# A change to a kernel

A Trainium2 kernel in raw Bass. Each change is traced through the code before it is run; then its result is given, and at the end why.

## The inputs

From the reference program:

~~~python
D_MODEL = 1024
BATCH = 1
SEQ = 1024
DEPTH = 1
DEC_BATCH = 8
DEC_SEQ = 8
PAST_LEN = 4096
PAGE_SIZE = 128
HEAD_DIM = 64
N_HEADS_SB = D_MODEL // (2 * HEAD_DIM)
N_HEADS_DIL = D_MODEL // (2 * HEAD_DIM)
SB_WIDTH = N_HEADS_SB * HEAD_DIM
DIL_WIDTH = N_HEADS_DIL * HEAD_DIM
MIX_WIDTH = SB_WIDTH + DIL_WIDTH
D_FF = 4 * D_MODEL
DILATED_PATTERNS = ((128, 1), (512, 4), (2048, 16))
MAX_WINDOW = 2048
Q_BLOCK = 128
SUB_BLOCK = 128
NUM_BUCKETS = 32
MAX_DISTANCE = MAX_WINDOW
RMS_EPS = 1e-6
SB_BIAS_INIT = -5.0
POOL_NUM = 5
POOL_DEN = 4
kernel_name = 'hymba_stickbreak_dilated_decoder_step'
_drawn_inputs = setup_inputs
def setup_inputs(seed: int = 0) -> dict:
    key = jax.random.key(seed)
    ks = jax.random.split(key, 20)
    f32 = jnp.float32
    n_pages = PAST_LEN // PAGE_SIZE
    n_pool = (POOL_NUM * DEC_BATCH * n_pages + POOL_DEN - 1) // POOL_DEN
    win_buf = min(MAX_WINDOW, PAST_LEN)
    nrm = lambda k, shape, s=1.0: jax.random.normal(k, shape, f32) * s
    page_table = jax.random.permutation(ks[6], n_pool)[:DEC_BATCH * n_pages]
    page_table = page_table.reshape(DEC_BATCH, n_pages).astype(jnp.int32)
    return {
        'x_prompt': nrm(ks[0], (BATCH, SEQ, D_MODEL)),
        'x_sample': nrm(ks[1], (DEC_BATCH, DEC_SEQ, D_MODEL)),
        'cache_sb_k': nrm(ks[2], (DEPTH, n_pool, PAGE_SIZE, N_HEADS_SB, HEAD_DIM)),
        'cache_sb_v': nrm(ks[3], (DEPTH, n_pool, PAGE_SIZE, N_HEADS_SB, HEAD_DIM)),
        'cache_win_k': nrm(ks[4], (DEPTH, DEC_BATCH, win_buf, N_HEADS_DIL, HEAD_DIM)),
        'cache_win_v': nrm(ks[5], (DEPTH, DEC_BATCH, win_buf, N_HEADS_DIL, HEAD_DIM)),
        'page_table': page_table,
        'rel_bias': nrm(ks[7], (NUM_BUCKETS, N_HEADS_DIL), 0.3),
        'g_attn': 1.0 + nrm(ks[8], (DEPTH, D_MODEL), 0.02),
        'w_in': nrm(ks[9], (DEPTH, D_MODEL, 3 * SB_WIDTH + 3 * DIL_WIDTH), D_MODEL ** -0.5),
        'sb_bias': SB_BIAS_INIT + nrm(ks[17], (DEPTH, N_HEADS_SB), 0.3),
        'g_out_sb': 1.0 + nrm(ks[10], (DEPTH, SB_WIDTH), 0.02),
        'g_out_dil': 1.0 + nrm(ks[11], (DEPTH, DIL_WIDTH), 0.02),
        'w_out': nrm(ks[12], (DEPTH, MIX_WIDTH, D_MODEL), MIX_WIDTH ** -0.5),
        'g_mlp': 1.0 + nrm(ks[13], (DEPTH, D_MODEL), 0.02),
        'w_up': nrm(ks[14], (DEPTH, D_MODEL, D_FF), D_MODEL ** -0.5),
        'w_down': nrm(ks[15], (DEPTH, D_FF, D_MODEL), D_FF ** -0.5),
        'g_final': 1.0 + nrm(ks[16], (D_MODEL,), 0.02),
    }
def setup_inputs(seed=0):
    import zlib
    import numpy as np
    out = dict(_drawn_inputs(seed))
    spreads = {}
    factors = {'g_out_sb': 5.032, 'g_out_dil': 5.141, 'g_mlp': 3.597, 'g_final': 2.848}
    for name, (base, spread) in spreads.items():
        noise = np.random.default_rng([zlib.crc32(name.encode()), seed]).standard_normal(out[name].shape)
        drawn = base * np.exp(spread * noise) if base else spread * noise
        out[name] = jnp.asarray(drawn.astype(out[name].dtype))
    for name, factor in factors.items():
        out[name] = (out[name] * factor).astype(out[name].dtype)
    return out
~~~

## The kernel

This version passes the check below. Parts that the changes do not touch are left out, as marked.

~~~python
from contextlib import ExitStack
import concourse.bass as bass
from concourse import mybir
F32 = mybir.dt.float32
F32R = mybir.dt.float32r
BF16 = mybir.dt.bfloat16
I32 = mybir.dt.int32
ALU = mybir.AluOpType
ACT = mybir.ActivationFunctionType
AX_X = mybir.AxisListType.X
ds = bass.ds
P = 128
D_MODEL = 1024
KC = D_MODEL // P
SEQ = 1024
B, TS = 8, 8
NS = B * TS
T = SEQ + NS
HEADS, HD = 8, 64
W = HEADS * HD
PAIRS = HEADS // 2
D_FF = 4 * D_MODEL
WIN = 2048
# ... lines 24 to 28 left out
LD = DIST0 + P
NB = 4
BW = T // NB
def load_tokens(nc, cx, x_prompt, x_sample, ident, xT):
    half = KC // 2
    tiles = [(t * P, P) for t in range(QT)] + [(SEQ, NS)]
    with ExitStack() as st:
# ... lines 36 to 39 left out
        with nc.Block() as block:
            @block.sync
            def _(sp):
                for t, (t0, n) in enumerate(tiles):
                    if t >= 2:
                        sp.wait_ge(loaded[t % 2], 16 * (t // 2))
                    src = x_prompt[0, t0:t0 + n, :] if n == P else x_sample.rearrange("b t d -> (b t) d")
                    sp.dma_start(xin[0:n, t, :], src).then_inc(loaded[t % 2], 16)
            @block.tensor
            def _(pe):
# ... lines 50 to 64 left out
            def _(dve):
                out_of_psum(dve, dve.tensor_copy, left_out, 0)
            @block.scalar
            def _(act):
                out_of_psum(act, lambda dst, src: act.activation(dst, src, ACT.Copy), right_out, half)
def in_banks(x):
    return x.rearrange("p (b n) -> p b n", n=BW)
class Norm:
    def __init__(self, nc, cx, st, tag, src, gain, ones, groups, sq, total, hi, lo, load=None):
        self.nc, self.cx, self.src, self.gain, self.ones, self.groups = nc, cx, src, gain, ones, groups
        self.per = KC // groups
        self.sq, self.total, self.hi, self.lo, self.load_from = sq, total, hi, lo, load
        self.root = st.enter_context(nc.sbuf_tensor(f"{tag}_root", [P, groups, T], F32))
        self.fetched = [cx.sem(f"{tag}_fetched{i}") for i in range(KC // 2)] if load is not None else None
        self.squared, self.added, self.summed = (cx.sem(f"{tag}_squared"), cx.sem(f"{tag}_added"),
                                                 cx.sem(f"{tag}_summed"))
        self.rooted, self.inverted, self.normed = (cx.sem(f"{tag}_rooted"), cx.sem(f"{tag}_inverted"),
                                                   cx.sem(f"{tag}_normed"))
        self.hi_done, self.lo_done = cx.sem(f"{tag}_hi_done"), cx.sem(f"{tag}_lo_done")
    def sync(self, sp):
        if self.load_from is not None:
            rows = self.load_from.rearrange("(c p) t -> p c t", p=P)
            for i in range(KC // 2):
                sp.dma_start(self.src[:, 2 * i:2 * i + 2, :], rows[:, 2 * i:2 * i + 2, :]).then_inc(self.fetched[i], 16)
    def scalar(self, act):
        spare = 0
        for c in range(KC):
            if self.load_from is not None and c % 2 == 0:
                act.wait_ge(self.fetched[c // 2], 16)
            out = self.root[:, c // self.per, :]
            if c % self.per:
                if spare >= 2:
                    act.wait_ge(self.added, spare - 1)
                out = self.sq[:, spare % 2, :]
                spare += 1
            act.activation(out, self.src[:, c, :], ACT.Square).then_inc(self.squared, 1)
        for g in range(self.groups):
            act.wait_ge(self.summed, g + 1)
            act.activation(in_banks(self.root[:, g, :]), self.total[:, g, :, 0:BW], ACT.Sqrt, bias=self.cx.eps[:, 0:1],
                           scale=1.0 / (self.per * P)).then_inc(self.rooted, 1)
        for c in range(KC):
            act.wait_ge(self.normed, c + 1)
            act.activation(self.hi[:, c, :], self.sq[:, c % 2, :], ACT.Copy).then_inc(self.hi_done, 1)
    def tensor(self, pe):
        for g in range(self.groups):
            pe.wait_ge(self.added, (g + 1) * (self.per - 1))
            for b in range(NB):
                last = pe.matmul(self.total[:, g, b, 0:BW], self.ones[:, :], self.root[:, g, b * BW:(b + 1) * BW],
                                 start=True, stop=True)
            last.then_inc(self.summed, 1)
    def vector(self, dve):
        spare = 0
        for c in range(KC):
            if c % self.per:
                dve.wait_ge(self.squared, c + 1)
                if spare:
                    dve.wait_ge(self.added, spare)
                x = self.root[:, c // self.per, :]
                dve.tensor_tensor(x, x, self.sq[:, spare % 2, :], ALU.add).then_inc(self.added, 1)
                spare += 1
        for g in range(self.groups):
            dve.wait_ge(self.rooted, g + 1)
            dve.reciprocal(self.root[:, g, :], self.root[:, g, :]).then_inc(self.inverted, 1)
        def low(c):
            dve.wait_ge(self.hi_done, c + 1)
            dve.tensor_tensor(self.lo[:, c, :], self.sq[:, c % 2, :], self.hi[:, c, :].bitcast(F32),
                              ALU.subtract).then_inc(self.lo_done, 1)
        for c in range(KC):
            if c % self.per == 0:
                dve.wait_ge(self.inverted, c // self.per + 1)
            if c >= 2:
                dve.wait_ge(self.lo_done, c - 1)
            dve.scalar_tensor_tensor(out=self.sq[:, c % 2, :], in0=self.src[:, c, :], scalar=self.gain[:, c:c + 1],
                                     in1=self.root[:, c // self.per, :], op0=ALU.mult,
                                     op1=ALU.mult).then_inc(self.normed, 1)
            if c >= 1:
                low(c - 1)
        low(KC - 1)
def split_first(pool, ring):
    for s in range(2):
        pool.wait_ge(ring.fetched[s], 16)
        pool.tensor_copy(ring.hi[:, s, :], ring.raw[:, s, :]).then_inc(ring.hi_done, 1)
        pool.wait_ge(ring.hi_done, s + 1)
        pool.tensor_tensor(out=ring.lo[:, s, :], in0=ring.raw[:, s, :], in1=ring.hi[:, s, :].bitcast(F32),
                           op=ALU.subtract).then_inc(ring.lo_done, 1)
class WeightRing:
    def __init__(self, nc, cx, st, tag):
        self.raw = st.enter_context(nc.sbuf_tensor(f"{tag}_raw", [P, 2, 2048], F32))
        self.hi = st.enter_context(nc.sbuf_tensor(f"{tag}_w_hi", [P, 2, 2048], F32R))
        self.lo = st.enter_context(nc.sbuf_tensor(f"{tag}_w_lo", [P, 2, 2048], F32R))
        self.fetched = [cx.sem(f"{tag}_fetched{s}") for s in range(2)]
        self.hi_done, self.lo_done = cx.sem(f"{tag}_hi_done"), cx.sem(f"{tag}_lo_done")
def as_chunks(w, s, k):
    return w[:, s, :].rearrange("p (k n) -> p k n", k=k)
def split_products(pe, out, w_hi, w_lo, x_hi, x_lo, k, kn, w_cols):
    for part, (w, x) in enumerate(((w_hi, x_hi), (w_hi, x_lo), (w_lo, x_hi))):
        for b in range(NB):
# ... lines 162 to 176 stand in the diff
                def fetch(i, s):
                    col = i * 2 * PW + s * PW
                    col = col if isinstance(i, int) else sp.snap(col)
                    if not (isinstance(i, int) and i == 0):
                        sp.wait_ge(ring.lo_done, i * 2 + s - 1)
                    sp.dma_start(as_chunks(ring.raw, s, KC), weights[:, ds(col, PW)].rearrange(
                        "(c p) n -> p c n", p=P)).then_inc(ring.fetched[s], 16)
                def turn(i, more):
                    for s in range(2):
                        if more:
                            fetch(i + 1, s)
                        if store is not None:
                            for c in range(2):
                                row = i * 4 * P + (s * 2 + c) * P
                                row = row if isinstance(i, int) else sp.snap(row)
# ... lines 192 to 198 stand in the diff
                turn(turns - 1, False)
                if store is not None:
                    for c in range(2):
# ... lines 202 to 213 stand in the diff
                split_first(pool, ring)
                with pool.Fori(0, turns - 1) as i:
                    for s in range(2):
                        pool.wait_ge(ring.hi_done, i * 2 + s + 3)
                        pool.tensor_tensor(out=ring.lo[:, s, :], in0=ring.raw[:, s, :],
# ... lines 219 to 257 stand in the diff
    OC = KC
    turns = D_FF // G
    with ExitStack() as st:
        ring = WeightRing(nc, cx, st, "mlp")
        act_h = st.enter_context(nc.sbuf_tensor("mlp_h", [P, 2, T], F32))
        h_hi = st.enter_context(nc.sbuf_tensor("mlp_h_hi", [P, GC, T], F32R))
        h_lo = st.enter_context(nc.sbuf_tensor("mlp_h_lo", [P, GC, T], F32R))
        acc = st.enter_context(nc.psum_tensor("mlp_acc", [P, 2, NB, 512], F32))
        norm = Norm(nc, cx, st, "mlp_norm", sq=act_h, total=acc, hi=hi, lo=lo, **norm_args)
        up_done, down_done = cx.sem("mlp_up_done"), cx.sem("mlp_down_done")
        relu_done, square_done, h_hi_done, h_lo_done = (cx.sem("mlp_relu_done"), cx.sem("mlp_square_done"),
                                                        cx.sem("mlp_h_hi_done"), cx.sem("mlp_h_lo_done"))
        added = cx.sem("mlp_added")
        with nc.Block() as block:
            @block.sync
            def _(sp):
                def fetch(i, n):
                    s = n % 2
                    if n < 2:
                        col = i * G + n * (G // 2)
                        col = col if isinstance(i, int) else sp.snap(col)
                        src = w_up[:, ds(col, G // 2)].rearrange("(k p) n -> p k n", p=P)
                        dst = as_chunks(ring.raw, s, KC)
                    else:
                        row = i * G if isinstance(i, int) else sp.snap(i * G)
                        src = w_down[ds(row, G), (n - 2) * 512:(n - 1) * 512].rearrange("(k p) n -> p k n", p=P)
                        dst = as_chunks(ring.raw, s, GC)
                    if n >= 2 or not (isinstance(i, int) and i == 0):
                        sp.wait_ge(ring.lo_done, i * 4 + n - 1)
                    sp.dma_start(dst, src).then_inc(ring.fetched[s], 16)
                for n in range(4):
                    fetch(0, n)
                with sp.Fori(1, turns) as i:
# ... lines 291 to 293 left out
            def _(pool):
                rows = WIN - TS
                def low(i, n):
                    pool.wait_ge(ring.hi_done, i * 4 + n + 1)
                    pool.tensor_tensor(out=ring.lo[:, n % 2, :], in0=ring.raw[:, n % 2, :],
                                       in1=ring.hi[:, n % 2, :].bitcast(F32), op=ALU.subtract).then_inc(ring.lo_done, 1)
                def move(i, n):
                    src, dst = caches[n // 2]
                    r0 = (n % 2) * (rows // 2)
                    pool.dma_start(
                        dst[0, ds(i, 1), r0:r0 + rows // 2, :, :].rearrange("o (a r) h d -> (o a) (r h d)", a=15),
                        src[0, ds(i, 1), r0 + TS:r0 + TS + rows // 2, :, :].rearrange(
                            "o (a r) h d -> (o a) (r h d)", a=15)).then_inc(moved, 16)
                split_first(pool, ring)
# ... lines 308 to 311 left out
                with pool.Fori(1, turns) as i:
# ... lines 313 to 315 left out
                pool.wait_ge(moved, turns * 64)
            @block.scalar
            def _(act):
                norm.scalar(act)
                act.wait_ge(ring.lo_done, 2)
                def split_piece(i, n):
                    s = n % 2
                    act.wait_ge(ring.fetched[s], i * 32 + (n // 2) * 16 + 16)
# ... lines 324 to 327 left out
                    act.activation(ring.hi[:, s, :], ring.raw[:, s, :], ACT.Copy).then_inc(ring.hi_done, 1)
                def hidden(i, c):
# ... lines 330 to 332 left out
                    act.activation(in_banks(act_h[:, s, :]), acc[:, s, :, 0:BW], ACT.Relu).then_inc(relu_done, 1)
                    act.wait_ge(relu_done, i * GC + c + 3)
                    act.activation(act_h[:, s, :], act_h[:, s, :], ACT.Square).then_inc(square_done, 1)
# ... lines 336 to 338 left out
                    act.activation(h_hi[:, c, :], act_h[:, s, :], ACT.Copy).then_inc(h_hi_done, 1)
                def turn(i):
                    if not isinstance(i, int):
                        split_piece(i, 0)
                        split_piece(i, 1)
                    hidden(i, 0)
                    hidden(i, 1)
                    split_piece(i, 2)
                    hidden(i, 2)
                    hidden(i, 3)
                    split_piece(i, 3)
# ... lines 350 to 353 left out
            def _(pe):
                norm.tensor(pe)
                pe.wait_ge(norm.rooted, norm.groups)
                pe.sem_inc(down_done, OC)
                pe.sem_inc(relu_done, 2)
                def turn(i):
                    for c in range(GC):
                        if c % 2 == 0:
                            pe.wait_ge(ring.lo_done, i * 4 + c // 2 + 1)
                        if c < 2:
                            pe.wait_ge(added, i * OC + OC - 1 + c)
                        else:
                            pe.wait_ge(relu_done, i * GC + c + 1)
                        s = c // 2
                        for k in range(KC):
                            if isinstance(i, int) and c == 0:
                                pe.wait_ge(norm.lo_done, k + 1)
                            last = split_products(pe, acc[:, c % 2, :, :], as_chunks(ring.hi, s, KC),
                                                  as_chunks(ring.lo, s, KC), hi, lo, k, KC,
                                                  slice((c % 2) * P, (c % 2 + 1) * P))
                        last.then_inc(up_done, 1)
                    for c in range(OC):
                        if c % 4 == 0:
                            pe.wait_ge(ring.lo_done, i * 4 + c // 4 + 3)
                        if c < 2:
                            pe.wait_ge(relu_done, i * GC + c + 5)
                        else:
                            pe.wait_ge(added, i * OC + OC + c - 1)
                        s = c // 4
                        for k in range(GC):
                            if c == 0:
                                pe.wait_ge(h_lo_done, i * GC + k + 3)
                            last = split_products(pe, acc[:, c % 2, :, :], as_chunks(ring.hi, s, GC),
                                                  as_chunks(ring.lo, s, GC), h_hi, h_lo, k, GC,
                                                  slice((c % 4) * P, (c % 4 + 1) * P))
                        last.then_inc(down_done, 1)
# ... lines 390 to 393 left out
            def _(dve):
                dve.sem_inc(added, OC)
                dve.sem_inc(h_lo_done, 2)
# ... lines 397 to 406 left out
def store_stage(nc, cx, xT, g_final, y_prompt, y_sample, ident):
    SLOTS = 4
    tiles = [(t * P, P) for t in range(QT)] + [(SEQ, NS)]
    with ExitStack() as st:
        gain = st.enter_context(nc.sbuf_tensor("y_gain", [P, D_MODEL], F32))
        y = st.enter_context(nc.sbuf_tensor("y", [P, len(tiles), D_MODEL], F32))
        square = st.enter_context(nc.sbuf_tensor("y_square", [P, 2, D_MODEL], F32))
        total = st.enter_context(nc.sbuf_tensor("y_total", [P, len(tiles)], F32))
        root = st.enter_context(nc.sbuf_tensor("y_root", [P, len(tiles)], F32))
        inv = st.enter_context(nc.sbuf_tensor("y_inv", [P, len(tiles)], F32))
        turned = st.enter_context(nc.psum_tensor("y_turned", [P, SLOTS, D_MODEL], F32))
        gain_in, turn_done, squared, rooted, inverted, scaled, stored = (cx.sem(f"y_{n}") for n in (
            "gain_in", "turn_done", "squared", "rooted", "inverted", "scaled", "stored"))
        with nc.Block() as block:
            @block.tensor
            def _(pe):
# ... lines 423 to 429 left out
            def _(act):
                for t, (t0, n) in enumerate(tiles):
# ... lines 432 to 437 left out
                    act.activation(root[0:n, t:t + 1], total[0:n, t:t + 1], ACT.Sqrt, bias=cx.eps[0:n, 0:1],
                                   scale=1.0 / D_MODEL).then_inc(rooted, 1)
            @block.vector
            def _(dve):
# ... lines 442 to 449 left out
            def _(sp):
                sp.dma_start(gain[:, :], bass.AP(g_final.tensor, g_final.offset, [[0, P], [1, D_MODEL]])).then_inc(gain_in, 16)
                for t, (t0, n) in enumerate(tiles):
                    sp.wait_ge(scaled, t + 1)
                    dst = y_prompt[0, t0:t0 + n, :] if n == P else y_sample.rearrange("b t d -> (b t) d")
                    sp.dma_start(dst, y[0:n, t, :]).then_inc(stored, 16)
                sp.wait_ge(stored, 16 * len(tiles))
def natural_stage(nc, cx, rel_bias, one_hot, ln_count, by_distance, qkvT, ident, outs):
# ... lines 458 to 461 left out
    with ExitStack() as st:
        def sb(name, shape, dt=F32):
            return st.enter_context(nc.sbuf_tensor(f"na_{name}", shape, dt))
# ... lines 465 to 469 left out
        acc = st.enter_context(nc.psum_tensor("na_acc", [HEADS, 2, 512], F32))
        fetched, picked, summed, bias_stored = (cx.sem("na_fetched"), cx.sem("na_picked"), cx.sem("na_summed"),
# ... lines 472 to 474 left out
        stored = [cx.sem(f"na_stored{s}") for s in range(3)]
        with nc.Block() as block:
            @block.sync
            def _(sp):
# ... lines 479 to 491 left out
            def _(pool):
# ... lines 493 to 501 left out
            def _(pe):
# ... lines 503 to 519 left out
            def _(act):
# ... lines 521 to 527 left out
            def _(dve):
# ... lines 529 to 540 left out
def prompt_stage(nc, cx, qkvT, oT, by_distance, sb_bias, neg_causal, ident, fold, v_nat):
# ... lines 542 to 544 left out
    WS = 4
# ... lines 546 to 548 left out
    with ExitStack() as st:
        def sb(name, shape, dt=F32):
            return st.enter_context(nc.sbuf_tensor(f"pr_{name}", shape, dt))
# ... lines 552 to 557 left out
        bias = sb("bias", [P, HEADS, SEQ])
# ... lines 559 to 576 left out
        def sem(name):
            return cx.sem(f"pr_{name}")
# ... lines 579 to 583 left out
        logits, topped, lowered, exped, inverted, dil_weights = (sem("logits"), sem("topped"), sem("lowered"),
# ... lines 585 to 602 left out
        with nc.Block() as block:
            @block.sync
            def _(sp):
                def load(j, x):
                    kind, h = x // 2, x % 2
                    rows = [j * P + (g * W + h * HD) for g in (3 * kind, 3 * kind + 1)]
                    rows = rows if isinstance(j, int) else [sp.snap(a) for a in rows]
# ... lines 610 to 619 left out
                for x in range(4):
# ... lines 621 to 626 left out
                    if x == 1:
                        for h in range(HEADS):
                            first = by_distance.offset + h * LD + DIST0 - (SEQ - 1)
# ... lines 630 to 635 left out
            def _(pool):
# ... lines 637 to 677 left out
                def store(j, kind, n):
# ... lines 679 to 682 left out
                def turn(j, prev):
                    if prev is None:
                        split_first_v()
                    else:
                        split(j, 0)
                    split(j, 1)
                    if prev is not None:
                        store(prev, DIL, prev * 2 + 1)
                    split(j, 2)
                    split(j, 3)
                    store(j, SB, j * 2)
# ... lines 694 to 698 left out
            def _(pe):
# ... lines 700 to 721 left out
                def turn(j, t):
                    kind = units[t][0]
                    pe.wait_ge(sb_weights if kind == SB else dil_weights, j * HU + (t % HU + 1))
                    pe.wait_ge(turned_out, j * NU + (t + 1))
                    pe.sem_inc(cx.passed, 1)
                    for a in range(0, width(t), P):
                        last = pe.transpose(t_ps[:, a:a + P], take[:, t % WS, a:a + P], ident[:, :])
                    last.then_inc(turned, 1)
# ... lines 730 to 900 left out
def sample_stage(nc, cx, qkvT, oT, by_distance, sb_bias, page_table, sb_caches, win_caches, new_v, neg_new, own_head,
                 same_token, ident):
    DIL, SB = 0, 1
    R = NS
# ... lines 905 to 911 left out
    KS, VS, VH, WS = 2, 2, 3, 5
# ... lines 913 to 924 left out
    use = {n: n + (n > 0) + (n > 3) for n in range(NU)}
# ... lines 926 to 928 left out
    with ExitStack() as st:
        def sb(name, shape, dt=F32):
            return st.enter_context(nc.sbuf_tensor(f"sa_{name}", shape, dt))
# ... lines 932 to 942 left out
        bias = sb("bias", [R, WIN + TS])
# ... lines 944 to 976 left out
        w_turned, w_hi_done, w_out, valued = (cx.sem("sa_w_turned"), cx.sem("sa_w_hi_done"), cx.sem("sa_w_out"),
                                              cx.sem("sa_valued"))
        inverted, owned, stored = cx.sem("sa_inverted"), cx.sem("sa_owned"), cx.sem("sa_stored")
# ... lines 980 to 998 left out
        with nc.Block() as block:
            @block.sync
            def _(sp):
# ... lines 1002 to 1012 left out
                def load(b, n, dst, sem, cache_w, cache_p):
# ... lines 1014 to 1055 left out
            def _(pool):
# ... lines 1057 to 1063 left out
                def queries(b, k):
                    done = b * 12 + k * 6
                    for part, x in enumerate((new_hi, new_lo)):
                        pool.tensor_copy(newk[:, k, part, :, :], x[:, 2 * k + 1, :, ds(b * TS, TS)]).then_inc(q_copied, 1)
                        done = done + 1
                        for half in range(2):
                            rows = slice(half * HD, (half + 1) * HD)
                            dst = qd[rows, k, part, :].rearrange("p (c x) -> p c x", x=P + 2)[:, :, half:half + NS - 7:HEADS]
# ... lines 1072 to 1104 left out
            def _(pe):
# ... lines 1106 to 1146 left out
                def turn_weights(b, n):
                    if kind[n] == DIL:
                        pe.wait_ge(dil_weights, b + 1)
                        src = logit[:, offs[n]:offs[n] + wide[n]]
                    else:
                        pe.wait_ge(sb_weights, b * 9 + n - 2)
                        src = take[:, (n - 3) % WS, 0:wide[n]]
# ... lines 1154 to 1161 left out
                def values(b, n):
# ... lines 1163 to 1166 left out
                    for i in range(v_size[n]):
                        rows = P if i < tiles[n] else TS
# ... lines 1169 to 1201 left out
            def _(act):
                act.dma_start(maskf[:, :], neg_new).then_inc(tables_in, 16)
                for t in range(TS):
                    rows = slice(t * HEADS, (t + 1) * HEADS)
# ... lines 1206 to 1219 left out
                def gate(b, n):
# ... lines 1221 to 1231 left out
                    act.activation(stay[:, n % 2, 0:w], s_ps[0:R, n % 2, 0:w], ACT.Sigmoid, scale=-SCALE,
                                   bias=zb[:, 1:2]).then_inc(gates, 1)
# ... lines 1234 to 1285 left out
            def _(dve):
# ... lines 1287 to 1290 left out
                dve.scalar_tensor_tensor(out=two_pages[:, :], in0=pair[:, :, 1], scalar=float(PB), in1=pair[:, :, 0],
                                         op0=ALU.mult, op1=ALU.add).then_inc(pages_paired, 1)
# ... lines 1293 to 1298 left out
                dve.tensor_scalar(zb[:, 1:2], zb[:, 0:1], -1.0, None, ALU.mult).then_inc(tables_ready, 1)
                dve.wait_ge(tables_ready, 5)
                def keys_lo(b, n):
# ... lines 1302 to 1304 left out
                    for c in range(PAIRS):
                        dve.wait_ge(kT_hi_done, b * NK + PAIRS * (t_count[n] - 1) + c + 1)
                        dve.tensor_tensor(kT_lo[:, n % 2, c, 0:w], kt_ps[:, c, 0:w],
                                          kT_hi[:, n % 2, c, 0:w].bitcast(F32), ALU.subtract).then_inc(kT_lo_done, 1)
                def dilated(b, n):
# ... lines 1310 to 1329 left out
                    if n == 2:
# ... lines 1331 to 1333 left out
                        dve.tensor_scalar(top[:, 1:2], top[:, 0:1], -1.0, None, ALU.mult).then_inc(lowered, 1)
                def softened(b):
                    dve.wait_ge(exped, b + 1)
                    dve.reciprocal(top[:, 3:4], top[:, 2:3]).then_inc(inverted, 1)
                    dve.wait_ge(inverted, b + 1)
                    dve.tensor_scalar(logit[:, :], logit[:, :], top[:, 3:4], None, ALU.mult).then_inc(dil_weights, 1)
                def broken(b, n):
# ... lines 1341 to 1351 left out
                    dve.tensor_tensor_scan(prod[:, s, 512 - w:512][:, ::-1], back, back, prod[:, s, 512:513],
                                           ALU.mult, ALU.bypass).then_inc(scanned, 1)
                    dve.wait_ge(scanned, b * 9 + n - 2)
                    x = take[:, (n - 3) % WS, 0:w]
                    dve.tensor_tensor(x, x, prod[:, s, 513 - w:513], ALU.mult).then_inc(sb_weights, 1)
                def weights_lo(b, n):
                    dve.wait_ge(w_hi_done, b * NU + n + 1)
                    t = tiles[n]
                    if t:
                        last = dve.tensor_tensor(wtsT[:, n % 2, 0:t, 1, :], w_ps[:, 0:t * R].rearrange(
                            "p (t r) -> p t r", r=R), wtsT[:, n % 2, 0:t, 0, :].bitcast(F32), ALU.subtract)
                    if new[n]:
                        last = dve.tensor_tensor(wtsT[0:TS, n % 2, t, 1, :], w_ps[0:TS, t * R:(t + 1) * R],
                                                 wtsT[0:TS, n % 2, t, 0, :].bitcast(F32), ALU.subtract)
                    last.then_inc(w_out, 1)
                def fourth_low(b, n):
                    if whole[n]:
                        dve.wait_ge(v_hi_done, b * NU + n + 1)
                        dve.tensor_tensor(v_lo[:, n % VH, 3, :], v_in[:, n % VS, 3, :], v_hi[:, n % VH, 3, :].bitcast(F32),
                                          ALU.subtract).then_inc(v_lo4_done, 1)
                def own_heads(b, k):
                    dve.wait_ge(valued, b * NU + NU + (3 if k == DIL else NU))
                    dve.tensor_tensor(o_own[:, :], o_ps[:, :], own[:, :], ALU.mult).then_inc(owned, 1)
                def step(b, prev, s):
                    if s == LAG + 1 and prev is not None:
                        own_heads(prev, SB)
                    if s == LAG + 4 and b is not None:
                        own_heads(b, DIL)
                    if b is not None:
# ... lines 1381 to 1388 left out
                    if bv is not None:
                        weights_lo(bv, n)
                    bv, n = unit(b, prev, s - (LAG - 1))
                    if bv is not None:
# ... lines 1393 to 1395 left out
class Semaphores:
    def __init__(self, nc, stack):
        self.nc, self.stack = nc, stack
        self.passed = self.sem("passed")
    def sem(self, name):
        return self.stack.enter_context(self.nc.semaphore(name))
def gains_stage(nc, cx, gains, ident_in, ident, ones):
    fetched, filled = cx.sem("gains_fetched"), cx.sem("gains_filled")
    with nc.Block() as block:
        @block.sync
        def _(sp):
            total = 0
            for dst, src in gains:
                sp.dma_start(dst, src.rearrange("(c p) -> p c", p=P), allow_slow_non_contiguous=True).then_inc(fetched, 16)
                total += 16
            sp.dma_start(ident[:, :], ident_in).then_inc(fetched, 16)
            sp.wait_ge(fetched, total + 16)
        @block.vector
        def _(dve):
            dve.memset(ones[:, :], 1.0).then_inc(filled, 1)
            dve.memset(cx.eps[:, :], EPS).then_inc(filled, 1)
            dve.wait_ge(filled, 2)
def decoder_step(nc, a, o):
    with ExitStack() as stack:
        cx = Semaphores(nc, stack)
        def sb(name, shape, dt=F32):
            return stack.enter_context(nc.sbuf_tensor(name, shape, dt))
        qkvT = nc.dram_tensor("qkvT", [6 * W, T], F32).ap()
        oT_dram = nc.dram_tensor("oT", [2 * W, T], F32).ap()
        by_distance = nc.dram_tensor("by_distance", [HEADS, LD], F32).ap()
        xT = sb("xT", [P, KC, T])
        ident, ones = sb("ident", [P, P]), sb("ones", [P, P])
        cx.eps = sb("eps", [P, 1])
        g_attn, g_out, g_mlp = (sb(n, [P, KC]) for n in ("g_attn", "g_out", "g_mlp"))
        y_p, y_s, sbk_p, sbv_p, sbk_s, sbv_s, wk_p, wv_p, wk_s, wv_s = o
        half = KC // 2
        gains_stage(nc, cx, [(g_attn[:, :], a["g_attn"][0]), (g_out[:, 0:half], a["g_out_sb"][0]),
                             (g_out[:, half:], a["g_out_dil"][0]), (g_mlp[:, :], a["g_mlp"][0])],
                    a["ident"], ident, ones)
        load_tokens(nc, cx, a["x_prompt"], a["x_sample"], ident, xT)
# ... lines 1436 to 1443 stand in the diff
        prompt_stage(nc, cx, qkvT, oT_dram, by_distance, a["sb_bias"], a["neg_causal"], ident, a["fold"], (sbv_p, wv_p))
        sample_stage(nc, cx, qkvT, oT_dram, by_distance, a["sb_bias"], a["page_table"],
                     (a["cache_sb_k"], a["cache_sb_v"]), (a["cache_win_k"], a["cache_win_v"]),
                     (tails[1], sbv_s[0]), a["neg_new"], a["own_head"], a["same_token"], ident)
        with ExitStack() as st:
# ... lines 1449 to 1456 stand in the diff
        store_stage(nc, cx, xT, a["g_final"], y_p, y_s, ident)
_INS = ['x_prompt', 'x_sample', 'cache_sb_k', 'cache_sb_v', 'cache_win_k', 'cache_win_v', 'page_table', 'rel_bias',
        'g_attn', 'w_in', 'sb_bias', 'g_out_sb', 'g_out_dil', 'w_out', 'g_mlp', 'w_up', 'w_down', 'g_final']
_HEAD = (HEADS, HD)
_OUTS = [(1, SEQ, D_MODEL), (B, TS, D_MODEL), (1, 1, SEQ) + _HEAD, (1, 1, SEQ) + _HEAD, (1, B, TS) + _HEAD,
         (1, B, TS) + _HEAD, (1, 1, SEQ) + _HEAD, (1, 1, SEQ) + _HEAD, (1, B, WIN) + _HEAD, (1, B, WIN) + _HEAD]
def shape_constants():
    import math
    import numpy as np
    big = np.float32(-1e30)
    dist = DIST0 - np.arange(LD)
    count = ((dist >= 0) & (dist <= 128)).astype(int) + ((dist >= 0) & (dist % 4 == 0) & (dist <= 512)) \
        + ((dist >= 0) & (dist % 16 == 0) & (dist <= 2048))
    d = np.maximum(dist, 1).astype(np.float32)
    exact, buckets = 16, 32
    large = exact + (np.log(d / exact) / math.log(WIN / exact) * (buckets - exact)).astype(np.int32)
    bucket = np.where(dist < exact, np.maximum(dist, 0), np.minimum(large, buckets - 1))
    one_hot = (np.arange(buckets)[:, None] == bucket[None, :]).astype(np.float32)
    ln_count = np.where(count > 0, np.log(np.maximum(count, 1)), big).astype(np.float32)
    row = np.arange(NS)
    row2 = np.arange(2 * NS) % NS
    return {
        "ident": np.eye(P, dtype=np.float32),
        "neg_causal": np.where(np.arange(P)[None, :] < np.arange(P)[:, None], 0, big).astype(np.float32),
        "one_hot": one_hot,
        "fold": (np.arange(P)[None, None, :] == (np.arange(P) % HD)[:, None, None] + HD * np.arange(2)[None, :, None]
                 ).astype(np.float32),
        "ln_count": np.ascontiguousarray(np.broadcast_to(ln_count, (HEADS, LD))),
        "neg_new": np.where(np.arange(TS)[None, :] < (row // HEADS)[:, None], 0, big).astype(np.float32),
        "own_head": (np.arange(W)[None, :] // HD == (row2 % HEADS)[:, None]).astype(np.float32),
        "same_token": (np.arange(TS)[None, :] == (row2 // HEADS)[:, None]).astype(np.float32),
    }
def kernel(**inputs):
# ... lines 1490 to 1499 left out
    outs = [nc.dram_tensor(f"out_{i}", shape, F32, kind="ExternalOutput").ap() for i, shape in enumerate(_OUTS)]
    decoder_step(nc, args, outs)
    r = _run(nc, [arrays], core_ids=[0])
    return tuple(r.results[0][f"out_{i}"] for i in range(len(_OUTS)))
~~~

## The check

Each version is built for the chip and then run in the instruction-level simulator with its race detector on. The run must end, and the outputs must be finite and agree with the reference within bounds. A version can fail by a data race, a semaphore race, a deadlock, NaN or inf, wrong values, a read of memory that it has not written, or a refusal by the build. The simulator fills memory that was never written with NaN and refuses most reads of bytes that still belong to an earlier tile.

## Change 1, to the kernel above

~~~diff
--- before.py
+++ after.py
@@ -162,15 +162,23 @@
             last = pe.matmul(out[:, b, 0:BW], w[:, k, w_cols], x[:, k, b * BW:(b + 1) * BW],
                              start=(k == 0 and part == 0), stop=(k == kn - 1 and part == 2))
     return last
-def dense_stage(nc, cx, tag, weights, hi, lo, turns, norm_args, store=None, residual=None):
+def dense_stage(nc, cx, tag, weights, src, gain, ones, groups, hi, lo, turns, load=None, store=None, residual=None):
     PW = 256
+    per = KC // groups
     with ExitStack() as st:
         ring = WeightRing(nc, cx, st, tag)
         out = st.enter_context(nc.sbuf_tensor(f"{tag}_out", [P, 2, T], F32))
+        root = st.enter_context(nc.sbuf_tensor(f"{tag}_root", [P, groups, T], F32))
         acc = st.enter_context(nc.psum_tensor(f"{tag}_acc", [P, 2, NB, 512], F32))
-        norm = Norm(nc, cx, st, f"{tag}_norm", sq=out, total=acc, hi=hi, lo=lo, **norm_args)
-        stored = [cx.sem(f"{tag}_stored{s}") for s in range(2)]
+        src_in = [cx.sem(f"{tag}_src_in{i}") for i in range(KC // 2)] if load is not None else None
+        squared, added, summed, rooted, inverted = (cx.sem(f"{tag}_{n}") for n in (
+            "squared", "added", "summed", "rooted", "inverted"))
+        hi_done, lo_done = cx.sem(f"{tag}_x_hi_done"), cx.sem(f"{tag}_x_lo_done")
+        stored = [cx.sem(f"{tag}_stored{s}") for s in range(2)] if store is not None else None
+        res_added = cx.sem(f"{tag}_res_added") if residual is not None else None
         acc_done, acc_out = cx.sem(f"{tag}_acc_done"), cx.sem(f"{tag}_acc_out")
+        results = [(s, c, g) for s in range(2) for c in range(2) for g in range(groups)]
+        NQ = len(results)
         with nc.Block() as block:
             @block.sync
             def _(sp):
@@ -192,7 +200,10 @@
                                 sp.wait_ge(acc_out, i * 4 + s * 2 + c + 3)
                                 sp.dma_start(store[ds(row, P), :], out[:, c, :]).then_inc(stored[c], 16)
                 fetch(0, 0)
-                norm.sync(sp)
+                if load is not None:
+                    rows = load.rearrange("(c p) t -> p c t", p=P)
+                    for i in range(KC // 2):
+                        sp.dma_start(src[:, 2 * i:2 * i + 2, :], rows[:, 2 * i:2 * i + 2, :]).then_inc(src_in[i], 16)
                 fetch(0, 1)
                 with sp.Fori(0, turns - 1) as i:
                     turn(i, True)
@@ -202,12 +213,27 @@
                         sp.wait_ge(stored[c], turns * 32 + 16)
             @block.scalar
             def _(act):
-                norm.scalar(act)
+                spare = 0
+                for c in range(KC):
+                    if load is not None and c % 2 == 0:
+                        act.wait_ge(src_in[c // 2], 16)
+                    act.activation(hi[:, c, :], src[:, c, :], ACT.Copy, scale=gain[:, c:c + 1]).then_inc(hi_done, 1)
+                    dst = root[:, c // per, :]
+                    if c % per:
+                        if spare >= 2:
+                            act.wait_ge(added, spare - 1)
+                        dst = out[:, spare % 2, :]
+                        spare += 1
+                    act.activation(dst, src[:, c, :], ACT.Square).then_inc(squared, 1)
+                for g in range(groups):
+                    act.wait_ge(summed, g + 1)
+                    act.activation(in_banks(root[:, g, :]), acc[:, 1, :, 0:BW], ACT.Sqrt, bias=cx.eps[:, 0:1],
+                                   scale=1.0 / (per * P)).then_inc(rooted, 1)
                 act.wait_ge(ring.lo_done, 2)
                 with act.Fori(0, turns - 1) as i:
                     for s in range(2):
                         act.wait_ge(ring.fetched[s], i * 16 + 32)
-                        act.wait_ge(acc_done, i * 4 + s * 2 + 2)
+                        act.wait_ge(acc_done, i * NQ + (s + 1) * (NQ // 2))
                         act.activation(ring.hi[:, s, :], ring.raw[:, s, :], ACT.Copy).then_inc(ring.hi_done, 1)
             @block.gpsimd
             def _(pool):
@@ -219,39 +245,72 @@
                                            in1=ring.hi[:, s, :].bitcast(F32), op=ALU.subtract).then_inc(ring.lo_done, 1)
             @block.tensor
             def _(pe):
-                norm.tensor(pe)
-                pe.wait_ge(norm.rooted, norm.groups)
+                def sums():
+                    for g in range(groups):
+                        pe.wait_ge(added, (g + 1) * (per - 1))
+                        if g:
+                            pe.wait_ge(rooted, g)
+                        for b in range(NB):
+                            last = pe.matmul(acc[:, 1, b, 0:BW], ones[:, :], root[:, g, b * BW:(b + 1) * BW],
+                                             start=True, stop=True)
+                        last.then_inc(summed, 1)
+                    pe.wait_ge(rooted, groups)
                 def turn(i):
-                    for s in range(2):
+                    for q, (s, c, g) in enumerate(results):
                         pe.wait_ge(ring.lo_done, i * 2 + s + 1)
-                        for c in range(2):
-                            pe.wait_ge(acc_out, i * 4 + s * 2 + c + 1)
-                            for k in range(KC):
-                                if isinstance(i, int) and s == 0 and c == 0:
-                                    pe.wait_ge(norm.lo_done, k + 1)
-                                last = split_products(pe, acc[:, c, :, :], as_chunks(ring.hi, s, KC),
-                                                      as_chunks(ring.lo, s, KC), hi, lo, k, KC, slice(c * P, (c + 1) * P))
-                            last.then_inc(acc_done, 1)
+                        pe.wait_ge(acc_out, i * NQ + q + 1)
+                        for k in range(per):
+                            if isinstance(i, int) and s == 0 and c == 0:
+                                pe.wait_ge(lo_done, g * per + k + 1)
+                            last = split_products(pe, acc[:, q % 2, :, :], as_chunks(ring.hi, s, KC)[:, g * per:],
+                                                  as_chunks(ring.lo, s, KC)[:, g * per:], hi[:, g * per:], lo[:, g * per:],
+                                                  k, per, slice(c * P, (c + 1) * P))
+                        last.then_inc(acc_done, 1)
+                        if isinstance(i, int) and q == 0:
+                            sums()
                 turn(0)
                 with pe.Fori(1, turns) as i:
                     turn(i)
             @block.vector
             def _(dve):
                 dve.sem_inc(acc_out, 2)
-                norm.vector(dve)
                 if store is not None:
                     for c in range(2):
                         dve.sem_inc(stored[c], 16)
+                else:
+                    dve.sem_inc(res_added, 2)
+                spare = 0
+                for c in range(KC):
+                    dve.wait_ge(hi_done, c + 1)
+                    dve.scalar_tensor_tensor(out=lo[:, c, :], in0=src[:, c, :], scalar=gain[:, c:c + 1],
+                                             in1=hi[:, c, :].bitcast(F32), op0=ALU.mult,
+                                             op1=ALU.subtract).then_inc(lo_done, 1)
+                    if c % per:
+                        dve.wait_ge(squared, c + 1)
+                        if spare:
+                            dve.wait_ge(added, spare)
+                        x = root[:, c // per, :]
+                        dve.tensor_tensor(x, x, out[:, spare % 2, :], ALU.add).then_inc(added, 1)
+                        spare += 1
+                for g in range(groups):
+                    dve.wait_ge(rooted, g + 1)
+                    dve.reciprocal(root[:, g, :], root[:, g, :]).then_inc(inverted, 1)
+                dve.wait_ge(inverted, groups)
                 with dve.Fori(0, turns) as i:
-                    for s in range(2):
-                        for c in range(2):
-                            dve.wait_ge(acc_done, i * 4 + s * 2 + c + 1)
-                            if store is not None:
-                                dve.wait_ge(stored[c], i * 32 + s * 16 + 16)
-                                dve.tensor_copy(in_banks(out[:, c, :]), acc[:, c, :, 0:BW]).then_inc(acc_out, 1)
-                            else:
-                                x = in_banks(residual[:, ds(i * 4 + (s * 2 + c), 1), :].rearrange("p o t -> p (o t)"))
-                                dve.tensor_tensor(x, x, acc[:, c, :, 0:BW], ALU.add).then_inc(acc_out, 1)
+                    for q, (s, c, g) in enumerate(results):
+                        dve.wait_ge(acc_done, i * NQ + q + 1)
+                        if store is not None:
+                            dve.wait_ge(stored[c], i * 32 + s * 16 + 16)
+                        else:
+                            dve.wait_ge(res_added, i * NQ + q + 1)
+                        dve.tensor_tensor(in_banks(out[:, q % 2, :]), acc[:, q % 2, :, 0:BW], in_banks(root[:, g, :]),
+                                          ALU.mult).then_inc(acc_out, 1)
+                        if residual is not None:
+                            x = residual[:, ds(i * 4 + (s * 2 + c), 1), :].rearrange("p o t -> p (o t)")
+                            dve.wait_ge(acc_out, i * NQ + q + 3)
+                            dve.wait_ge(res_added, i * NQ + q + 2)
+                            dve.sem_inc(cx.passed, 1)
+                            dve.tensor_tensor(x, x, out[:, q % 2, :], ALU.add).then_inc(res_added, 1)
 def mlp_stage(nc, cx, w_up, w_down, hi, lo, xT, norm_args, caches, moved):
     G = 512
     GC = G // P
@@ -1436,8 +1495,7 @@
         with ExitStack() as st:
             hi = st.enter_context(nc.sbuf_tensor("n1_hi", [P, KC, T], F32R))
             lo = st.enter_context(nc.sbuf_tensor("n1_lo", [P, KC, T], F32R))
-            dense_stage(nc, cx, "qkv", a["w_in"][0], hi, lo, 6 * W // 512,
-                        dict(src=xT, gain=g_attn, ones=ones, groups=1), store=qkvT)
+            dense_stage(nc, cx, "qkv", a["w_in"][0], xT, g_attn, ones, 1, hi, lo, 6 * W // 512, store=qkvT)
         tails = [x[0, :, WIN - TS:WIN, :, :] for x in (wk_s, wv_s)]
         natural_stage(nc, cx, a["rel_bias"], a["one_hot"], a["ln_count"], by_distance, qkvT, ident,
                       [(sbv_p, sbv_s[0], 2 * W), (sbk_p, sbk_s[0], W), (wv_p, tails[1], 5 * W), (wk_p, tails[0], 4 * W)])
@@ -1449,8 +1507,8 @@
             hi = st.enter_context(nc.sbuf_tensor("n2_hi", [P, KC, T], F32R))
             lo = st.enter_context(nc.sbuf_tensor("n2_lo", [P, KC, T], F32R))
             with nc.sbuf_tensor("o_all_T", [P, KC, T], F32) as o_in:
-                dense_stage(nc, cx, "out", a["w_out"][0], hi, lo, D_MODEL // 512,
-                            dict(src=o_in, gain=g_out, ones=ones, groups=2, load=oT_dram), residual=xT)
+                dense_stage(nc, cx, "out", a["w_out"][0], o_in, g_out, ones, 2, hi, lo, D_MODEL // 512, load=oT_dram,
+                            residual=xT)
             mlp_stage(nc, cx, a["w_up"][0], a["w_down"][0], hi, lo, xT,
                       dict(src=xT, gain=g_mlp, ones=ones, groups=1),
                       [(a["cache_win_k"], wk_s), (a["cache_win_v"], wv_s)], cx.sem("window_moved"))
~~~

### Trace

1. Hunks in order.
 - Signature and allocations: `Norm` leaves `dense_stage`. `root` [P, groups, T] and semaphores `src_in`, `squared`, `added`, `summed`, `rooted`, `inverted`, `x_hi_done`, `x_lo_done`, `res_added` are declared here, plus `results` and `NQ`.
 - Sync: the source load moves inline.
 - Scalar: `hi` = src*gain is written before the norm is known; squares go to `root`/`out`; Sqrt reads `acc[:, 1]`; the ring wait uses `NQ`.
 - Tensor: `sums()` runs after result 0; results are split by group; the acc slot is `q % 2`.
 - Vector: `lo`, adds, reciprocal, then the multiply by `root` and, for the residual, an add into `xT`.
 - Two call sites change. `mlp_stage` still builds `Norm` from its own `norm_args`.

2. Algebra. Is it valid to move the inverse norm past the product? The factor depends only on the token (free index t) and group. The ones matmul puts the same sum on all 128 partitions, so `root[:, g, t]` matches any output row. For qkv, groups=1, per=8, scale 1/1024. For out, groups=2, per=4, scale 1/512, and chunks 0..3 and 4..7 are the two gained halves. The sum over g of root_g times the partial product equals the old value. `lo` is src*gain minus `hi`, the same split as before without the common factor. Values agree.

3. Squares, groups=1. ACT c=0 writes `root[:, 0]`; c=1 writes `out` slot 0, c=2 slot 1, c=3 (spare 2) waits `added >= 1`, c=7 (spare 6) waits `added >= 5`. DVE at c waits `squared >= c+1`, which also covers the c=0 write, and `added >= spare` for its own accumulation. Slot reuse: spare 6 overwrites spare 4, whose add makes `added` 5. Correct.
 Groups=2: spares 0..5, three per group; `root[:, 1]` is first written by ACT at c=4 and first read at c=5 after `squared >= 6`. Could ACT and DVE wait on each other? DVE's add c needs ACT's c; ACT's c needs only the add two spares earlier. No cycle.

4. Source arrival in out. ACT waits `src_in[c // 2]` at c=0,2,4,6, a dedicated semaphore per DMA, full 16. DVE reads `src[:, c]` only after `hi_done >= c+1`, which follows ACT's wait. `fetch(0, 1)` has no wait for integer i=0, so the queue does not stall.

5. `sums()` and PSUM. Result 0 goes to `acc[:, 0]`, four banks; sums go to `acc[:, 1]`, the other four. PE waits `added >= (g+1)*(per-1)`: 7 for qkv; 3, then 6 for out. Before g=1 it waits `rooted >= 1`, so ACT has read group 0's banks. It then waits `rooted >= groups` before result 1 starts in `acc[:, 1]`. DVE cannot read `acc[:, 0]` until `acc_done >= 1`. Each bank opens with `start=True`, so no stale accumulation survives; the Trainium skill's PSUM page states that such a first matmul clears the bank's written bits and overwrites. ACT overwrites `root[g]` only after `summed >= g+1`, carried by the last matmul; matmuls complete in order.

6. Start of PE. Is `lo` complete where it is used? qkv: q=0 waits `lo_done` 1..8. Out: q=0 (g=0) waits 1..4; q=1 (0,0,1) waits 5..8; later results use only these chunks. `lo_done` follows `hi_done`. Slices `[:, g * per:]` give chunks 4..7 for g=1 with k in 0..3, and `kn=per` puts start on k=0, stop on k=3. The ring's chunk k holds weight rows k*128 on, matching. Does PE's late `sums()` deadlock? Result 0 needs only ring.lo_done 1, `lo_done` and `acc_out >= 1` (seeded 2); none depends on `summed`. DVE finishes all `lo` and adds before waiting on `rooted`. It closes.

7. acc slots. With n = i*NQ+q, PE waits `acc_out >= n+1`; that is 2 + (n-1) evacuations, so result n-2 is out. NQ is even, so parity carries over turns. n=2 waits 3: result 0 read. Out's last, n=15, waits 16: result 13 read. DVE waits `acc_done >= n+1`. Correct.

8. Ring reuse. ACT's iteration i overwrites `ring.hi[s]` after `acc_done >= i*NQ + (s+1)*(NQ//2)`. Out: s=0 needs 4 (q=0..3 use s=0), s=1 needs 8. qkv: 2 and 4, as before. Pool writes `lo` after ACT's hi increment, so PE is past both. `act.wait_ge(ring.lo_done, 2)` stays.

9. Evacuation, qkv. `out[:, q % 2]` is slot c. The wait `stored[c] >= i*32 + s*16 + 16` passes at the seed first, then after each store. Were square scratches still in use? `rooted` implies all adds finished, and the c=7 `squared >= 8` covers ACT's writes. SP still waits `acc_out >= i*4+s*2+c+3`, and NQ=4 keeps that count.

10. Evacuation, out. `res_added` is seeded 2. Writing `out[:, q % 2]` for n waits `res_added >= n+1`, so add n-2 has read that slot. The residual add waits `acc_out >= n+3` (2 + n+1, its own product landed) and `res_added >= n+2` (add n-1 landed, needed since g=0 and g=1 update the same `xT` chunk). n=0: 1, 3, 2. n=15: 16, 18, 17. All are met by earlier DVE work alone. The Trainium skill's VectorE page warns that same-engine read-after-write needs a semaphore; both such reads have one. `reciprocal` to multiply is covered by `inverted >= groups`. `cx.passed` has no printed waiter, and DVE's increments sit in their own block.

11. Legality. The multiply has one PSUM input and one SBUF input; shapes are [P, 4, 272] on all three. `ds(i*4 + s*2 + c, 1)` reaches 7 at i=1. The activation uses a [128,1] scale pointer, which the Trainium skill's ScalarE page lists as an operand. Whether Copy honours that pointer is the one open builder point: the same page says function results are taken on scale*in + bias. Element type F32R on `hi` and `lo` is as written before by ACT and DVE. Semaphores: qkv goes from 16 to 15, out from 20 to 18, so the pool is strained no further. Names `x_hi_done` and `hi_done` differ. SBUF sizes are unchanged.

12. Weighing. No mismatch of counts, slots or order was found. The riskiest new access is PE's use of `acc[:, 1]` for the sums between results 0 and 1, closed by `pe.wait_ge(rooted, groups)`; next is the double update of `xT`, closed by `dve.wait_ge(res_added, i * NQ + q + 2)`. The remaining doubt is the Copy with a pointer scale. The forecast is a pass.

Verdict before the run: it passes the check (chance of passing: 88 in 100).

### Result

The version failed with a data race.

~~~text
PsumBankConflict: PSUM bank conflict (core 0): PE WRITE(out_acc) and the earlier DVE READ(out_acc) both use PSUM bank 4, partitions 0-31, and nothing orders them: the earlier instruction is DVE instruction #1605 and engine PE is only synchronized with DVE instructions through #1603.
Prior Instruction I-11291 : DVE TensorTensor wait:S[out_res_added]>=R[DVE_tmp_11266] out=[dt.float32@out_out_set+1088:[[2176, 128], [1, 1088]]] in=[dt.float32@out_acc_set+2048:[[4096, 128], [512, 4], [1, 272]], dt.float32@out_root_set+1088:[[2176, 128], [1, 1088]]] op=AluOpType.mult  update:S[out_acc_out]++1
Current Instruction I-10774 :  PE Matmult wait:S[out_added]>=3 out=[dt.float32@out_acc_set+2048:[[4096, 128], [1, 272]]] in=[dt.float32@out_root_set:[[2176, 128], [1, 272]], dt.float32@ones_set:[[128, 128], [1, 128]]] start_tensor_calc=True stop_tensor_calc=True tile_size=(128, 128) tile_position=(0, 0) 
~~~

## Trying a fix

PE's matmul on `out_acc`+2048 (slot 1, bank 4), waiting `added >= 3`, is the first of `sums()`. The DVE read is an odd result's multiply. In `out`, `turns` is 2, so `pe.Fori(1, turns)` has one iteration and likely yields a plain int; `isinstance(i, int) and q == 0` then holds in turn 1 too, and `sums()` runs again. Result 8 waited `acc_out >= 9`, seed 2 plus results 0 to 6. Counting compute instructions, multiply 6 is #1603, its add #1604, multiply 7 #1605, still reading slot 1. The added guard omits `i == 0`, which `fetch` has. The sums must run once, in turn 0; a further `acc_out` wait would only order a needless repeat. The similar `lo_done` guard repeats a met wait, so it stays.

~~~diff
--- before.py
+++ after.py
@@ -267,5 +267,5 @@
                                                   k, per, slice(c * P, (c + 1) * P))
                         last.then_inc(acc_done, 1)
-                        if isinstance(i, int) and q == 0:
+                        if isinstance(i, int) and i == 0 and q == 0:
                             sums()
                 turn(0)
~~~

With `i == 0` the sums write `acc[:, 1]` only before result 1, when no DVE multiply has read it. In turn 1, result 9 waits `acc_out >= 10`, which covers multiply 7. No count moves: ACT waits `summed` only to `groups`, which turn 0 supplies. The qkv stage keeps its behaviour. What remains is what the stop hid: the last eight results, the MLP, `store_stage` and the numerical comparison, including Copy with a pointer scale. A pass is likely. Chance of passing: 91 in 100.

The patched version passed the check.

The pass confirms that the one-trip loop ran `sums()` a second time; the patched version was not run on a chip. The patch cures the fault: the second `sums()` is gone, and no wait is added. It gives up no overlap and no part of the change. The `lo_done` test beside it could take `i == 0` as well, but its repeat in turn 1 meets waits already satisfied, so nothing there needs mending.

## Why change 1 failed

The deciding rule is that a PE write and a DVE read of one PSUM bank and quadrant must be ordered. Before the change, `norm.tensor(pe)` stood outside `turn`, so the sums ran once. A chip is exposed too, since the hardware does not arbitrate such accesses and colliding reads mostly return wrong data; whether they overlap depends on timing (not run).

The trace in hindsight. Step 5 went wrong. It analysed `sums()` as running once, between results 0 and 1, and never examined the test `isinstance(i, int)` that guards the call, which also holds in turn 1 of `out`. Step 7 had the needed count: at n=8 only results 0 to 6 are known to be read. Step 12 repeats the slip: it calls PE's use of `acc[:, 1]` for the sums closed by `pe.wait_ge(rooted, groups)`, but in turn 1 that wait is already met and comes after the sums, so it does not order their writes behind DVE's read of result 7.

In the original kernel the same test, in PE's `turn` of `dense_stage`, guarded only `pe.wait_ge(norm.lo_done, k + 1)`, whose repeat in turn 1 is harmless. In `qkv` the loop has five trips, so the slip does not show there.

The run of the patched version settles step 11's doubt about Copy with a pointer scale for the build and the simulator: it passed. The counts in steps 7, 8, 10 and 11 recount correctly.

To carry over. When work that must happen once is put under a test such as `isinstance(i, int)`, evaluate that test for every call site's trip count, one-trip loops included, and ask what a second emission would write and which waits it would find already met.
